# A change to a kernel

A Trainium2 kernel in raw Bass. Each change is traced through the code before it is run; then its result is given, and at the end why.

## The inputs

From the reference program:

~~~python
D_MODEL = 1024
BATCH = 1
SEQ = 512
DEPTH = 2
N_A_LAYERS = DEPTH // 2
N_B_LAYERS = DEPTH - N_A_LAYERS
D_FF = 4 * D_MODEL
NORM_EPS = 1e-6
NEG = -1e30
DIFF_HEAD_DIM = 64
DIFF_HEADS = D_MODEL // (2 * DIFF_HEAD_DIM)
Q_BLOCK = 128
REL_BUCKETS = 32
REL_MAX_DIST = 128
REL_HEADS = 2 * DIFF_HEADS
NSA_HEAD_DIM = 64
NSA_HEADS = D_MODEL // NSA_HEAD_DIM
NSA_KV_HEADS = 4
NSA_GROUP = NSA_HEADS // NSA_KV_HEADS
CMP_LEN = 32
CMP_STRIDE = 16
CMP_HIDDEN = 256
SLC_LEN = 64
SLC_TOPK = 16
SLC_FORCED_LOCAL = 2
FORCE_BONUS = 1e4
WINDOW = 512
NSA_Q_BLOCK = 32
NSA_IN_COLS = NSA_HEADS * NSA_HEAD_DIM + 3 * NSA_HEADS
KV_COLS = 6 * NSA_KV_HEADS * NSA_HEAD_DIM
N_A = DEPTH // 2
N_B = DEPTH - N_A
PLE_DIM = 256
EPS = 1e-6
ROPE_THETA = 10000.0
A_HEADS = 4
A_DQK = 128
A_DV = 256
A_QK = A_HEADS * A_DQK
A_VW = A_HEADS * A_DV
A_CONV = 4
A_CHUNK = 64
A_COLS = 2 * A_QK + 3 * A_VW + 2 * A_HEADS
B_KV_HEADS = 4
B_HD = 128
DILATED_GROUPS = ((128, 1), (512, 4), (2048, 16))
def setup_inputs(seed=0):
    out = dict(first_inputs(seed))
    for name, value in second_inputs(seed + 1).items():
        if name != "x":
            out[name + "_2"] = value
    return out
def setup_inputs(seed=0):
    import zlib
    import numpy as np
    out = dict(_drawn_inputs(seed))
    spreads = {}
    factors = {'attn_norm': 5.327,
     'mlp_norm': 2.79,
     'a_subln': 6.844,
     'kv_ada_b': 6.995,
     'kv_norm': 8.0,
     'cmp_pos': 4.37,
     'final_norm': 2.691,
     'norm_kv_2': 4.522,
     'knorm_2': 8.0,
     'norm_b_2': 4.578,
     'qnorm_b_2': 8.0,
     'ple_norm_2': 5.075}
    for name, (base, spread) in spreads.items():
        noise = np.random.default_rng([zlib.crc32(name.encode()), seed]).standard_normal(out[name].shape)
        drawn = base * np.exp(spread * noise) if base else spread * noise
        out[name] = __import__('jax').numpy.asarray(drawn.astype(out[name].dtype))
    for name, factor in factors.items():
        out[name] = (out[name] * factor).astype(out[name].dtype)
    return out
~~~

## The kernel

This version passes the check below. Parts that the changes do not touch are left out, as marked.

~~~python
import math
from contextlib import ExitStack
import numpy as np
import concourse.bass as bass
from concourse import mybir
F32 = mybir.dt.float32
F32R = mybir.dt.float32r
ALU = mybir.AluOpType
ACT = mybir.ActivationFunctionType
AX = mybir.AxisListType
P = 128
T = 512
D = 1024
KC = D // P
# ... lines 15 to 24 left out
LAM_INIT = 0.8 - 0.6 * math.exp(-0.3 * 0)
GRP = 4
NCMP = (T - 32) // 16 + 1
FF = 4 * D
# ... lines 29 to 31 left out
HALF0 = {}
_n = 0
for _name, _c in STREAM:
    HALF0[_name] = _n
    _n += _c
N_HALF = _n
ADA_ALL = 112
# ... lines 39 to 45 stand in the diff
    COL0[_name] = _n
    _n += _c
N_COLS = _n
EXP_LN = "natural_log_exp_and_others"
EXP_TANH = "exp_and_others"
def bucket_of(dist):
    n = np.maximum(dist, 0)
# ... lines 53 to 57 left out
def constants():
# ... lines 59 to 62 left out
    out = {"oh": oh, "ident": np.eye(P, dtype=np.float32)}
    q = np.arange(T).reshape(NT, P)[:, ::-1].T
# ... lines 65 to 87 left out
def lay_out(i):
    i = {k: np.asarray(v, dtype=None) for k, v in i.items()}
    c = constants()
    def columns(v):
        return v.reshape(-1, P).T
    kv = i["w_kv"].reshape(D, 6, GRP * HD)
    cmp1 = i["cmp_w1"].reshape(2, 2, 8, P, 256).transpose(0, 1, 3, 2, 4).reshape(2, 2, P, HALF)
    b_in = tiles(i["b_w_in"][0][:, :D])
    stream = [
# ... lines 97 to 99 left out
        tiles(i["w_in_a_2"][0][:, :4 * D]), tiles(i["w_out_a_2"][0]),
        tiles(i["w_ple_gate_2"][0]),
        tiles(i["w_kv_2"]), tiles(i["w_in_b_2"][0]), tiles(i["w_out_b_2"][0]),
        tiles(i["w_ple_gate_2"][1]),
    ]
    for (name, n), s in zip(STREAM, stream):
        assert s.shape == (n, P, HALF), (name, s.shape)
    c["ple"] = np.ascontiguousarray(i["w_ple_2"].reshape(2, 2, P, D).transpose(0, 2, 1, 3).reshape(2, P, HALF))
# ... lines 108 to 113 stand in the diff
    bg[:, 0:4] = i["b_gate_a_2"][0].reshape(2, 4)
    parts = {
        "attn_norm": i["attn_norm"], "mlp_norm": i["mlp_norm"], "kv_norm": i["kv_norm"], "final_norm": i["final_norm"],
# ... lines 117 to 123 stand in the diff
    c["x"] = np.ascontiguousarray(i["x"][0].T.reshape(KC, P, T).transpose(1, 0, 2))
    c["c"] = np.ascontiguousarray(i["c"])
    c["rel"] = np.ascontiguousarray(i["rel_bias"])
    c["lam"] = np.ascontiguousarray(i["a_lambda"])
    c["pos"] = np.ascontiguousarray(i["cmp_pos"].reshape(2, 16, P).transpose(2, 0, 1))
    w2 = i["cmp_w2"].reshape(2, 2, P, HD).transpose(2, 0, 1, 3)
    c["cw2"] = np.ascontiguousarray(np.concatenate([w2, w2], axis=3))
    c["gw"] = np.ascontiguousarray(i["b_w_in"][0][:, D:].reshape(KC, P, 48).transpose(1, 0, 2))
    gm = np.zeros((KC, P, 128), np.float32)
    gm[:, :, 0:4] = i["w_in_a_2"][0][:, 4 * D:4 * D + 4].reshape(KC, P, 4)
    gm[:, :, 32:36] = i["w_in_a_2"][0][:, 4 * D + 4:].reshape(KC, P, 4)
    c["gm"] = np.ascontiguousarray(gm.transpose(1, 0, 2))
    c["p"] = np.ascontiguousarray(i["p_2"][:, 0].transpose(0, 2, 1).reshape(2, 2, P, T).transpose(0, 2, 1, 3))
    return c
def place(nc, ctx):
# ... lines 139 to 142 left out
    K = 1024
# ... lines 144 to 152 left out
    def t(name, shape, region, off=0, dt=F32):
        o = reg[region] + off
        m[name] = nc.alloc_sbuf_tensor_at(name, shape, dt, offset=base + o)
        return m[name]
# ... lines 157 to 168 left out
    t("wH", [P, 2, HALF], "split", 0, F32R)
    t("wL", [P, 2, HALF], "split", 16 * K, F32R)
    t("tmp", [P, 3, T], "scr")
    t("rstd", [P, T], "scr", 6 * K)
    s("cols", [P, N_COLS])
    s("mods", [P, ADA_ALL])
    s("ident", [P, P])
# ... lines 176 to 183 stand in the diff
    t("ce", [P, D], "misc")
    s("mstage", [P, 16])
    t("oh", [33, 640], "misc", 4 * K)
    t("rb", [33, HEADS], "misc", 7 * K)
    t("frow", [HEADS, 640], "misc", 8 * K)
    t("bt", [P, HEADS, T], "bias")
    t("qT", [P, A_H, T], "hid")
    t("kT", [P, A_H, T], "hid", 16 * K)
    t("vA", [P, NT, D], "misc")
    t("sA", [P, 2, T], "scr")
    t("pA0", [P, 2, T], "scr", 4 * K)
    t("pA1", [P, 2, T], "ada")
    t("ptA", [P, 2, T], "ada", 4 * K)
    t("oA", [P, 2, 4, P], "ada", 8 * K)
    t("sqA", [P, P], "ada", 12 * K)
    s("nm", [P, 64])
    s("rs", [P, 64])
    s("cc", [P, 4, 4])
# ... lines 202 to 282 left out
def program(nc, d, out):
    ctx = ExitStack()
    with ctx:
        sb = place(nc, ctx)
        x, hH, hL, raw, wH, wL, tmp, rstd = (sb[n] for n in ("x", "hH", "hL", "raw", "wH", "wL", "tmp", "rstd"))
        cols, mods, ident, one = sb["cols"], sb["mods"], sb["ident"], sb["one"]
        bank = ctx.enter_context(nc.psum_tensor("bank", [P, 8, T], F32))
        fscr = nc.dram_tensor("bias_rows", (HEADS, 640), F32, kind="Internal").ap()
        sems = {}
        def sem(name):
            if name not in sems:
                sems[name] = ctx.enter_context(nc.semaphore(name))
            return sems[name]
# ... lines 296 to 299 left out
        ada_in = [sem(f"ada_in{i}") for i in range(4)]
        ada_used = sem("ada_used")
        par_in, x_in = sem("par_in"), sem("x_in")
# ... lines 303 to 305 left out
        first_e, cb_ready = sem("first_e"), sem("cb_ready")
        mod_ready = sem("mod_ready")
        f_mm, f_row, f_out, bt_in = sem("f_mm"), sem("f_row"), sem("f_out"), sem("bt_in")
        lam_s, lam_ready = sem("lam_s"), sem("lam_ready")
# ... lines 310 to 316 left out
        def col(name, c=0):
            return cols[:, COL0[name] + c:COL0[name] + c + 1]
        def mod(c):
            return mods[:, c:c + 1]
        def hi(act, n):
            act.wait_ge(raw_in[n % 2], 16 * (n // 2 + 1))
            if n >= 2:
                act.wait_ge(half_used, n - 1)
            act.activation(wH[:, n % 2, :], raw[:, n % 2, :], ACT.Copy).then_inc(w_hi, 1)
        def lo(dve, n):
            dve.wait_ge(w_hi, n + 1)
            dve.tensor_tensor(wL[:, n % 2, :], raw[:, n % 2, :], wH[:, n % 2, :].bitcast(F32),
                              ALU.subtract).then_inc(w_lo, 1)
# ... lines 330 to 341 left out
        def tile_mm(pe, a, n0, tok=False, hbase=None, between=None, halves=(0, 1), at=0):
            def block(j, kk, m):
                s, k = (n0 + j) % 2, 4 * j + kk
                if tok:
                    l = (hH[:, k, m * P:(m + 1) * P], hL[:, k, m * P:(m + 1) * P])
                    r = wpart(s, kk, 0, 512)
                else:
                    l, r = wpart(s, kk, m * P, P), (hH[:, k, :], hL[:, k, :])
                return three(pe, bank[:, 4 * (a % 2) + m, :], l, r, k == 0, k == KC - 1)
            acc_wait(pe, a)
            for j in halves:
                pe.wait_ge(w_lo, n0 + j + 1)
                if j == 1 and a in DONE0:
                    for m in range(4):
                        for kk in range(4):
                            last = block(j, kk, m)
                        if m < 3:
                            last.then_inc(m_done, 1)
                    last.then_inc(half_used, 1)
                    continue
                for kk in range(4):
                    if hbase is not None:
                        pe.wait_ge(h_lo, hbase + 4 * j + kk + 1)
                    for m in range(4):
                        last = block(j, kk, m)
                    if between and j == 1 and kk == at:
                        between()
                last.then_inc(half_used, 1)
# ... lines 370 to 383 left out
        def sq_act(act, s, xwait, chunks):
            for c in chunks:
                xwait(act, c)
                if c >= 3:
                    if c - 2 < SUMMED[s]:
                        act.wait_ge(sq_sum, SUM0[s] + c - 2)
                    else:
                        act.wait_ge(stat_mm, STAT0[s] + c - 2 - SUMMED[s] + 1)
                act.activation(sq_slot(c), x[:, c, :], ACT.Square).then_inc(sq_done, 1)
        def sq_dve(dve, s, chunks):
            for c in chunks:
                dve.wait_ge(sq_done, KC * s + c + 1)
                if c >= 2:
                    dve.wait_ge(sq_sum, SUM0[s] + c - 1)
                dve.tensor_tensor(sq_slot(0), sq_slot(0), sq_slot(c), ALU.add).then_inc(sq_sum, 1)
        def stats_pe(pe, s, next_a):
            acc_wait(pe, next_a)
            if s == 0:
                pe.wait_ge(ready, 5)
            o = bank[:, 4 * (next_a % 2), :]
            pe.wait_ge(sq_sum, SUM0[s] + SUMMED[s] - 1)
            pe.matmul(o, sb["mean"][:, :], sq_slot(0), start=True, stop=False)
            for c in range(SUMMED[s], KC):
                pe.wait_ge(sq_done, KC * s + c + 1)
                pe.matmul(o, sb["mean"][:, :], sq_slot(c), start=False, stop=c == KC - 1).then_inc(stat_mm, 1)
        def rstd_act(act, s, next_a):
            act.wait_ge(stat_mm, STAT0[s] + KC - SUMMED[s])
            act.activation(rstd[:, :], bank[:, 4 * (next_a % 2), :], ACT.Ln, bias=one[:, 1:2]).then_inc(ln_done, 1)
            act.wait_ge(ln_done, s + 1)
            act.activation(rstd[:, :], rstd[:, :], ACT.Exp, scale=-0.5).then_inc(rstd_done, 1)
        def apply_dve(dve, p, s, scale, shift, mid=None, chunks=range(KC)):
            def product(c):
                dve.scalar_tensor_tensor(out=tmp[:, c % 3, :], in0=x[:, c, :], scalar=scale(c), in1=rstd[:, :],
                                         op0=ALU.mult, op1=ALU.mult).then_inc(tmp_done, 1)
            def rest(c):
                dve.wait_ge(h_hi, KC * p + c + 1)
                if shift is None:
                    dve.tensor_tensor(hL[:, c, :], tmp[:, c % 3, :], hH[:, c, :].bitcast(F32),
                                      ALU.subtract).then_inc(h_lo, 1)
                else:
                    dve.scalar_tensor_tensor(out=hL[:, c, :], in0=tmp[:, c % 3, :], scalar=shift(c),
                                             in1=hH[:, c, :].bitcast(F32), op0=ALU.add,
                                             op1=ALU.subtract).then_inc(h_lo, 1)
            dve.wait_ge(rstd_done, s + 1)
            def slot_wait(c):
                if c >= 3:
                    dve.wait_ge(h_lo, KC * p + c - 2)
            for c in chunks[0:2]:
                slot_wait(c)
                product(c)
            for c in chunks:
                if c + 2 in chunks:
                    slot_wait(c + 2)
                    product(c + 2)
                rest(c)
                if c == 4 and mid:
                    mid(dve)
        def apply_act(act, p, shift, mid=None, chunks=range(KC)):
            for c in chunks:
                act.wait_ge(tmp_done, KC * p + c + 1)
                if shift is None:
                    act.activation(hH[:, c, :], tmp[:, c % 3, :], ACT.Copy).then_inc(h_hi, 1)
                else:
                    act.activation(hH[:, c, :], tmp[:, c % 3, :], ACT.Identity, bias=shift(c)).then_inc(h_hi, 1)
                if c == 3 and mid:
                    mid(act)
# ... lines 450 to 452 left out
        def sq_two_act(act, xwait, chunks):
# ... lines 454 to 463 left out
        def sq_two_dve(dve, chunks):
            for c in chunks:
                for e, slot in enumerate((sq_slot, sq_slot2)):
# ... lines 467 to 469 left out
                    dve.tensor_tensor(slot(0), slot(0), slot(c), ALU.add).then_inc(sq_sum, 1)
# ... lines 471 to 485 left out
        def root_act(act, s, bank_, dst, eps):
            act.wait_ge(stat_mm, STAT0[6])
            act.activation(dst, bank_, ACT.Ln, bias=eps).then_inc(ln_done, 1)
            act.wait_ge(ln_done, s + 1)
            act.activation(dst, dst, ACT.Exp, scale=-0.5).then_inc(rstd_done, 1)
        def xw_loaded(eng, c):
# ... lines 492 to 497 left out
        def residual_dve(dve, a, c0, gate, each=None):
            for m in range(4):
# ... lines 500 to 502 left out
                if gate is None:
                    dve.tensor_tensor(x[:, c0 + m, :], o, x[:, c0 + m, :], ALU.add).then_inc(freed, 1)
                    continue
                dve.scalar_tensor_tensor(out=x[:, c0 + m, :], in0=o, scalar=gate(c0 + m), in1=x[:, c0 + m, :],
                                         op0=ALU.mult, op1=ALU.add).then_inc(freed, 1)
        def ada_sum(dve, slot, dst):
            return dve.tensor_tensor_reduce(slot, slot, sb["cb"][:, :], 1.0, 0.0, ALU.mult, ALU.add, dst)
        def ada_slot(j):
            return sb["adab"][:, j % 4, :] if j % 4 < 3 else sb["adac"][:, :]
        def ada_dve(dve, k):
            j = k - ADA_FIRST
            dve.wait_ge(ada_in[j % 4], 16 * (j // 4 + 2))
            ada_sum(dve, ada_slot(j), mod(k)).then_inc(ada_used, 1)
        def ada_load(sp, k):
            j = k - ADA_FIRST
            if j >= 4:
                sp.wait_ge(ada_used, j - 3)
            sp.dma_start(ada_slot(j), d["ada"][k]).then_inc(ada_in[j % 4], 16)
        def load_half(sp, n):
            if n >= N_HALF:
                return
            if n >= 2:
                sp.wait_ge(w_lo, n - 1)
            sp.dma_start(raw[:, n % 2, :], d["wts"][n]).then_inc(raw_in[n % 2], 16)
        block = ctx.enter_context(nc.Block())
        A_TILE = {"a_in": 0, "a_out": 6, "mlp0": 8, "kv": 24, "b_in": 27, "b_out": 29, "mlp1": 31, "m_in": 47,
# ... lines 529 to 535 left out
        nm, rs, cc, ssq = sb["nm"], sb["rs"], sb["cc"], sb["ssq"]
# ... lines 537 to 625 left out
        def diff_dve(dve):
            dve.wait_ge(bt_in, 16)
            dve.wait_ge(lam_ready, 2)
# ... lines 629 to 638 left out
            def mix(v):
# ... lines 640 to 644 left out
                dve.reciprocal(c[:, 0:2], rs[:, 2 * v:2 * v + 2]).then_inc(p_inv, 1)
# ... lines 646 to 649 left out
                dve.scalar_tensor_tensor(out=pslot(2 * v, w), in0=pslot(2 * v + 1, w), scalar=c[:, 3:4],
                                         in1=pslot(2 * v, w), op0=ALU.mult, op1=ALU.add).then_inc(p_mix, 1)
            def square(v):
# ... lines 653 to 657 left out
                dve.tensor_tensor_reduce(sq[:, :], o, o, 1.0, 0.0, ALU.mult, ALU.add, ssq[:, v:v + 1]).then_inc(o_sq, 1)
# ... lines 659 to 671 left out
            def part(c):
                dve.wait_ge(y_hi, PART[c])
                dve.tensor_tensor(hL[:, c, :], qT[:, c, :], hH[:, c, :].bitcast(F32), ALU.subtract).then_inc(y_lo, 1)
            def tail(e):
                r, i = divmod(e, NT)
                dve.wait_ge(y_hi, LATE_TAIL[e])
                dve.scalar_tensor_tensor(
# ... lines 679 to 681 left out
                    op0=ALU.mult, op1=ALU.subtract).then_inc(y_lo, 1)
# ... lines 683 to 705 left out
        def diff_act(act):
            def exps(v):
                e, i, h, w = pair(v)
                for m in range(2):
# ... lines 710 to 713 left out
                    act.activation(pslot(u, w), sA[:, m, 0:w], ACT.Exp, bias=nm[:, u:u + 1], scale=-1.0,
                                   accum_out=rs[:, u:u + 1]).then_inc(p_exp, 1)
            def copy_out(v):
                e, i, h, w = pair(v)
                act.wait_ge(t_mm, v + 1)
                act.activation(ptA[:, v % 2, 0:w], bank[:, 2 + v % 2, 0:w], ACT.Copy).then_inc(t_out, 1)
            def copy_o(v):
# ... lines 721 to 726 left out
                act.activation(oA[:, e % 2, hq, :], o, ACT.Copy, scale=cc[:, v % 4, 0:1]).then_inc(o_out, 1)
            def rstds(e):
                r = ssq[:, 4 * e:4 * e + 4]
                act.wait_ge(o_sq, 4 * (e + 1))
                act.activation(r, r, ACT.Ln, bias=one[:, 1:2], scale=1.0 / P).then_inc(r_ln, 1)
                act.wait_ge(r_ln, e + 1)
                act.activation(r, r, ACT.Exp, scale=-0.5).then_inc(r_exp, 1)
            def part(c):
# ... lines 735 to 737 left out
                act.activation(hH[:, c, :], qT[:, c, :], ACT.Copy).then_inc(y_hi, 1)
            def tail(e):
                r, i = divmod(e, NT)
                act.wait_ge(y_t, e + 1)
                if r == 0:
                    act.activation(qT[:, 0:4, i * P:(i + 1) * P], last_first(bank[:, 7, :]), ACT.Copy,
                                   scale=one[:, 3:4]).then_inc(o_flat, 1)
                    return
                act.wait_ge(acc_free[1], 4 * 2 + i + 1)
                act.activation(hH[:, 4 * r:4 * r + 4, i * P:(i + 1) * P],
                               last_first(bank[:, 7, :]), ACT.Copy, scale=one[:, 3:4]).then_inc(y_hi, 1)
# ... lines 749 to 770 left out
        def mlp_pe(pe, layer, hbase):
            n0, a0, b0 = HALF0[f"mlp{layer}"], A_TILE[f"mlp{layer}"], 4 * KC * layer
            with pe.Fori(0, 4) as g:
                for q in range(4):
# ... lines 775 to 781 left out
                    for j in range(2):
# ... lines 783 to 791 left out
                        for kk in range(4):
                            k = 4 * j + kk
                            if q == 0:
                                pe.wait_ge(h_lo, hbase - KC + k + 1)
                            if q == 2:
                                pe.wait_ge(hid_lo, g * 8 + (b0 + k + 1))
# ... lines 798 to 800 left out
        def mlp_act(act, layer, s, next_a, finish):
            n0, a0, b0 = HALF0[f"mlp{layer}"], A_TILE[f"mlp{layer}"], 4 * KC * layer
            def hi_ahead(g, n):
                act.wait_ge(raw_in[n % 2], g * 64 + 16 * (n // 2 + 1))
                act.wait_ge(half_used, g * 8 + (n - 1))
                act.activation(wH[:, n % 2, :], raw[:, n % 2, :], ACT.Copy).then_inc(w_hi, 1)
# ... lines 807 to 826 left out
            def squares(g, q):
                if True:
                    st = (a0 + q) % 2
                    act.wait_ge(half_used, g * 8 + (n0 + 2 * q + 2))
                    if q == 1:
                        act.wait_ge(hid_lo, g * 8 + (b0 + 4))
# ... lines 833 to 840 left out
        def mlp_dve(dve, layer, s, finish):
            n0, a0, b0 = HALF0[f"mlp{layer}"], A_TILE[f"mlp{layer}"], 4 * KC * layer
            def lo_ahead(g, n):
                dve.wait_ge(w_hi, g * 8 + (n + 1))
                dve.tensor_tensor(wL[:, n % 2, :], raw[:, n % 2, :], wH[:, n % 2, :].bitcast(F32),
                                  ALU.subtract).then_inc(w_lo, 1)
            def ada_sums(g, q):
                for c in range(4 * q, 4 * q + 4):
                    dve.wait_ge(ada_in[c % 4], g * 64 + 16 * ((32 + c) // 4 + 2))
                    if c == 0:
                        dve.wait_ge(mst, g + 1)
                    ada_sum(dve, ada_slot(c), sb["mstage"][:, c:c + 1]).then_inc(ada_used, 1)
            def ada_close(g, at):
                dve.wait_ge(ada_used, g * 16 + 48)
                dve.tensor_tensor(mods[:, at(48)], sb["mstage"][:, :], cols[:, at(COL0["ada_b"] + 48)],
                                  ALU.add).then_inc(mst, 1)
            def hidden(g, q):
                for m in range(4):
                    dve.wait_ge(hid_hi, g * 8 + (b0 + 4 * q + m + 1))
                    dve.tensor_tensor(relu[:, m, :], relu[:, m, :], relu[:, m, :], ALU.mult).then_inc(hid_sq, 1)
                for m in range(4):
                    dve.wait_ge(hid_sq, g * 8 + (b0 + 4 * q + m + 1))
                    dve.tensor_tensor(aL[:, 4 * q + m, :], relu[:, m, :], aH[:, 4 * q + m, :].bitcast(F32),
                                      ALU.subtract).then_inc(hid_lo, 1)
# ... lines 865 to 910 left out
        def mlp_sp(sp, layer):
            n0 = HALF0[f"mlp{layer}"]
            with sp.Fori(0, 4) as g:
                for nn in range(8):
# ... lines 915 to 918 left out
                    if layer == 0:
                        for r in range(2):
                            c = 2 * nn + r
                            sp.wait_ge(ada_used, g * 16 + (32 + c - 3))
                            sp.dma_start(ada_slot(c),
                                         d["ada"][bass.ds(g * 16 + (48 + c), 1)].rearrange("o p n -> (o p) n"))\
                                .then_inc(ada_in[c % 4], 16)
        def second_tile(dve, s, a, gate, used):
            def each(m):
                if m >= 2:
                    sq_dve(dve, s, [m + 2])
                if m == 3:
                    sq_dve(dve, s, [6])
                bank_done(dve, DONE0[a], m, used)
            residual_dve(dve, a, 4, gate, each)
        def mod_cols(dve, c0, n, step):
            dve.tensor_tensor(mods[:, c0:c0 + n], mods[:, c0:c0 + n], cols[:, COL0["ada_b"] + c0:COL0["ada_b"] + c0 + n],
                              ALU.add).then_inc(mod_ready, 1)
            dve.wait_ge(mod_ready, step + 1)
        def mod_scale(dve, c0, gain):
            g = COL0[gain[0]] + gain[1]
            dve.scalar_tensor_tensor(out=mods[:, c0:c0 + KC], in0=mods[:, c0:c0 + KC], scalar=1.0,
                                     in1=cols[:, g:g + KC], op0=ALU.add, op1=ALU.mult).then_inc(mod_ready, 1)
# ... lines 942 to 971 stand in the diff
            for name in ("cw2", "pos", "gw", "cmask"):
                sp.dma_start(sb[name].ap(), d[name]).then_inc(par2_in, 16)
            for n in range(12, 16):
                if n < 14:
                    for k in range(4):
                        ada_load(sp, 40 + 4 * (n - 12) + k)
                load_half(sp, n + 2)
        def act_first(act):
            for name, dst in (("cols", cols[:, :]), ("ident", ident[:, :]), ("oh", sb["oh"][:, :]),
                              ("rel", sb["rb"][0:BUCKETS, :]), ("lam", None)):
                if name == "lam":
                    act.dma_start(sb["lamb"][:, :, :], d["lam"].to_broadcast([P, 4, HD])).then_inc(par_in, 16)
# ... lines 984 to 1003 stand in the diff
                hi(act, 2 * a + 2)
                if a < 3:
                    hi(act, 2 * a + 3)
                act.wait_ge(half_used, 2 * a + 2)
                for m in range(4):
                    o, freed = evac(act, a, m)
                    dst = blocks(qT[:, 4 * a + m, :]) if a < 2 else kT[:, 4 * (a - 2) + m, :]
                    act.activation(dst, last_first(o) if a < 2 else o, ACT.Copy).then_inc(freed, 1)
# ... lines 1012 to 1015 left out
            sq_act(act, 1, xw_evac(6), EARLY)
            hi(act, 16)
            sq_act(act, 1, xw_evac(6), LATE)
            rstd_act(act, 1, 8)
            act.wait_ge(mod_ready, 5)
            apply_act(act, 1, lambda c: mod(24 + c), lambda e: hi(e, 17))
            def finish(mid):
                act.wait_ge(mod_ready, 8)
                apply_act(act, 2, lambda c: mod(96 + c), mid)
            mlp_act(act, 0, 2, 24, finish)
        def dve_first(dve):
            for dst, value in ((sb["mean"][:, :], 1.0 / D), (one[:, 1:2], EPS), (sb["rb"][32:33, :], NEG),
                               (one[:, 0:1], EPS * EPS), (sb["mean_eps"][:, :], EPS / D)):
                dve.memset(dst, value).then_inc(ready, 1)
# ... lines 1030 to 1064 stand in the diff
                    ada_dve(dve, 16 + 3 * n + k)
            dve.wait_ge(ada_used, 24)
            mod_cols(dve, 16, 24, 2)
            mod_scale(dve, 32, ("mlp_norm", 0))
            diff_dve(dve)
            lo(dve, 14)
            dve.wait_ge(cb_back, 32)
# ... lines 1072 to 1074 left out
            residual_dve(dve, 6, 0, lambda c: mod(16 + c))
            lo(dve, 15)
            sq_dve(dve, 1, [1, 2, 3])
# ... lines 1078 to 1080 left out
            mod_cols(dve, 40, 8, 4)
            lo(dve, 16)
            second_tile(dve, 1, 7, lambda c: mod(16 + c), 16)
            dve.wait_ge(mod_ready, 5)
            apply_dve(dve, 1, 1, lambda c: mod(32 + c), lambda c: mod(24 + c), lambda e: lo(e, 17))
            def finish(mid):
                dve.wait_ge(mst, 5)
                mod_scale(dve, 104, ("kv_norm", 0))
                mod_scale(dve, 56, ("attn_norm", 8))
                mod_scale(dve, 80, ("mlp_norm", 8))
                dve.wait_ge(mod_ready, 8)
# ... lines 1092 to 1104 stand in the diff
            tile_mm(pe, 7, 14)
            stats_pe(pe, 1, 8)
            mlp_pe(pe, 0, 16)
        N_KV, N_C0, N_B0, N_C1, N_B1 = (HALF0[n] for n in ("kv", "cmp0", "b_in0", "cmp1", "b_in1"))
        f_ff, f_lo, v_one = sem("f_ff"), sem("f_lo"), sem("v_one")
        c_ev, c_sq, c_e, c_y = sem("c_ev"), sem("c_sq"), sem("c_e"), sem("c_y")
        c2_mm, kc_ev, vb_set, vb_ev = sem("c2_mm"), sem("kc_ev"), sem("vb_set"), sem("vb_ev")
# ... lines 1112 to 1114 left out
        def spread(act, a, dst, shift):
            for m in range(4):
                o, freed = evac(act, a, m)
                s, g = m // 2, 2 * (m % 2)
                for j in range(2):
                    act.activation(dst[0:HD, s, g + j, :], o[j * HD:(j + 1) * HD, :], ACT.Copy)
                act.activation(dst[HD:P, s, g, 0:T - shift], o[0:HD, shift:T], ACT.Copy)
                act.activation(dst[HD:P, s, g + 1, 0:T - shift], o[HD:P, shift:T], ACT.Copy).then_inc(freed, 1)
        def flat_dve(dve, s):
# ... lines 1124 to 1126 left out
            for dst in (fH, fF):
                dve.tensor_tensor(dst[:, :, :].rearrange("p l (g n) -> p l g n", g=GRP), src, pos,
                                  ALU.add).then_inc(f_ff, 1)
            dve.wait_ge(f_ff, 2 * s + 2)
            dve.tensor_tensor(fL[:, :, :], fF[:, :, :], fH[:, :, :].bitcast(F32), ALU.subtract).then_inc(f_lo, 1)
# ... lines 1132 to 1145 left out
        def gelu_act(act, s, n):
            act.wait_ge(half_used, n)
            act.wait_ge(vb_set, 1)
            for m in range(2):
                act.activation(gx[:, s, m, :].rearrange("p (g n) -> p g n", g=GRP)[:, :, 0:NCMP],
                               bank[:, m, 0:GRP * NCMP].rearrange("p (g n) -> p g n", g=GRP),
                               ACT.Copy).then_inc(c_ev, 1)
            act.wait_ge(c_sq, 4 * s + 4)
            act.activation(gt[:, :, :], gt[:, :, :], ACT.Exp).then_inc(c_e, 1)
        def gelu_dve(dve, s):
# ... lines 1156 to 1159 left out
            dve.tensor_scalar(gt[:, :, :], gt[:, :, :], 0.044715, 1.0, ALU.mult, ALU.add).then_inc(c_sq, 1)
# ... lines 1161 to 1166 left out
            dve.tensor_scalar(gt[:, :, :], gt[:, :, :], 1.0, None, ALU.add).then_inc(c_y, 1)
            dve.wait_ge(c_y, 3 * s + 1)
            dve.reciprocal(gt[:, :, :], gt[:, :, :]).then_inc(c_y, 1)
# ... lines 1170 to 1213 left out
        def q_hi_act(act, a):
            for m in range(4):
                o = bank[:, 4 * (a % 2) + m, :]
                for e in range(2):
                    half = slice(e * HD, (e + 1) * HD)
                    act.activation(blocks(qs[a - 27][half, 2 * m + e, :]), last_first(o[half, :]),
                                   ACT.Copy).then_inc(q_hi, 1)
# ... lines 1221 to 1229 left out
        def ks_act(act):
            for i in range(NT):
                c = slice(i * P, (i + 1) * P)
                act.activation(ksH[:, :, :, c], kd[:, :, :, c], ACT.Copy).then_inc(ks_hi, 1)
        def ks_dve(dve):
            for i in range(NT):
                c = slice(i * P, (i + 1) * P)
                dve.wait_ge(ks_hi, i + 1)
                dve.tensor_tensor(ksL[:, :, :, c], kd[:, :, :, c], ksH[:, :, :, c].bitcast(F32),
                                  ALU.subtract).then_inc(ks_lo, 1)
# ... lines 1240 to 1328 left out
        def nsa_dve(dve):
            def bias_max(u):
# ... lines 1331 to 1334 left out
                for n, part, c, b, r in parts(u):
                    dve.tensor_tensor_reduce(sB[:, u % 2, part], bank[:, u % 2, part], sb["bt"][:, 4 * g + r, T - w:T],
                                             -SCALE, BIG, ALU.add, ALU.min, nm[:, c:c + 1]).then_inc(n_max, 1)
            def spread4(a):
                return a.rearrange("p (h o) -> p h o", o=1).to_broadcast([P, 4, HD])
            def out_unit(i, g, b):
                ou = o_unit(i, g, b)
                k = 2 * (i * GRP + g) + b - 1
                if b > 0:
# ... lines 1344 to 1346 left out
                    dve.reciprocal(c.rearrange("p (h o) -> p h o", o=1), p65[:, :, HD:HD + 1]).then_inc(n_w, 1)
# ... lines 1348 to 1368 left out
                dve.tensor_tensor(o, o, t, ALU.add).then_inc(n_o, 1)
            tmp3 = sb["ot"][:, :].rearrange("p (h d) -> p h d", h=4)
            def c_mask(i):
# ... lines 1372 to 1375 left out
                for e in range(2):
                    dve.scalar_tensor_tensor(
                        out=s2[:, e], in0=bank[:, 6 + e, 0:256].rearrange("p (h n) -> p h n", n=32), scalar=SCALE,
                        in1=cmask[:, i, 0:32].rearrange("p (o n) -> p o n", o=1).to_broadcast([P, 8, 32]),
                        op0=ALU.mult, op1=ALU.add).then_inc(x_s, 1)
# ... lines 1381 to 1383 left out
                dve.tensor_tensor(sc[:, :, :], sc[:, :, :],
                                  cx[:, 0, :].rearrange("p (h o) -> p h o", o=1).to_broadcast([P, HEADS, 32]),
                                  ALU.subtract).then_inc(x_sub, 1)
            def c_norm(i):
                dve.wait_ge(x_exp, i + 1)
                dve.tensor_reduce(cx[:, 1, :], sc[:, :, :], AX.X, ALU.add).then_inc(x_sum, 1)
# ... lines 1390 to 1394 left out
                dve.reciprocal(c, cx[:, 1, :]).then_inc(x_w, 1)
                dve.wait_ge(x_w, 3 * i + 2)
                dve.tensor_tensor(c, c, gate[:, i, :, 0], ALU.mult).then_inc(x_w, 1)
            def tail(i):
                for r in range(2):
                    dve.wait_ge(y_hi, 8 + 2 * i + r + 1)
                    dve.tensor_tensor(hL[:, 4 * r:4 * r + 4, i * P:(i + 1) * P],
                                      last_first(bank[:, 6 + r, :]),
                                      hH[:, 4 * r:4 * r + 4, i * P:(i + 1) * P].bitcast(F32),
                                      ALU.subtract).then_inc(y_lo, 1)
# ... lines 1405 to 1424 left out
        def nsa_act(act):
            def exps(u):
                if u >= 2:
                    act.wait_ge(n_t, u - 1)
                for n, part, c, b, r in parts(u):
                    act.wait_ge(n_max, n + 1)
                    act.activation(pB[:, u % 2, part], sB[:, u % 2, part], ACT.Exp, bias=nm[:, c:c + 1],
                                   scale=-1.0).then_inc(n_exp, 1)
            def copy_out(u):
                w = len(UNITS[u][3]) * UNITS[u][2]
                act.wait_ge(n_t, u + 1)
                act.activation(ptB[:, u % 2, 0:w], bank[:, 2 + u % 2, 0:w], ACT.Copy).then_inc(n_pt, 1)
            def c_exp(i):
                act.wait_ge(x_sub, i + 1)
                act.activation(sc[:, :, :], sc[:, :, :], ACT.Exp).then_inc(x_exp, 1)
            def c_copy(i):
# ... lines 1441 to 1443 left out
                act.activation(ptc[:, :], bank[:, 6, :], ACT.Copy).then_inc(x_pt, 1)
            def tail(i):
                for r in range(2):
                    act.wait_ge(y_t, 8 + 2 * i + r + 1)
                    act.activation(hH[:, 4 * r:4 * r + 4, i * P:(i + 1) * P],
                                   last_first(bank[:, 6 + r, :]), ACT.Copy).then_inc(y_hi, 1)
# ... lines 1450 to 1473 left out
        def act_second(act):
            for a in (24, 25, 26):
# ... lines 1476 to 1481 left out
                else:
                    for m in range(4):
                        o, freed = evac(act, a, m)
                        act.activation(vB[:, m, :, 0:HD], o.rearrange("p (g d) -> p g d", d=HD),
                                       ACT.Copy).then_inc(freed, 1)
# ... lines 1487 to 1830 left out
        def m_core_act(act):
            def exps(h):
# ... lines 1833 to 1836 left out
                for j in range(NT):
                    act.activation(wt[:, h % 2, j, j * P:(j + 1) * P], negD[:, h, j, :], ACT.Exp,
                                   bias=aC[:, j, h:h + 1]).then_inc(l_e, 1)
                    if j + 1 < NT:
                        act.activation(wt[:, h % 2, j, (j + 1) * P:T], negM[:, h, (j + 1) * P:T], ACT.Exp,
                                       bias=aC[:, j, h:h + 1]).then_inc(l_e, 1)
# ... lines 1843 to 2214 left out
        def head_copy(act, t):
            a = HTILES[t]
            for m in range(4):
# ... lines 2218 to 2221 left out
                act.activation(rw[:, m, :], o, ACT.Copy).then_inc(hn_cp, 1)
                act.activation(sw[0:HD, m, :], o[HD:P, :], ACT.Copy).then_inc(hn_cp, 1)
                act.activation(sw[HD:P, m, :], o[0:HD, :], ACT.Copy).then_inc(hn_cp, 1)
# ... lines 2225 to 2228 left out
        def head_rstds(act, t):
            a = HTILES[t]
            for m in range(4):
# ... lines 2232 to 2235 left out
                act.activation(hr[:, e % 2, :], bank[:, 4 * (a % 2) + m, :], ACT.Ln, bias=one[:, 1:2],
                               scale=float(D // P)).then_inc(acc_free[a % 2], 1)
                act.wait_ge(acc_free[a % 2], 4 * (a // 2) + m + 1)
                act.activation(hr[:, e % 2, :], hr[:, e % 2, :], ACT.Exp, scale=-0.5).then_inc(hn_ex, 1)
# ... lines 2240 to 2246 left out
        def head_rope(dve, t):
            tab = sb["rpK"] if t == 0 else sb["rpQ"]
            for m in range(4):
# ... lines 2250 to 2254 left out
                dve.tensor_tensor(rw[:, m, :], rw[:, m, :], sw[:, m, :], ALU.add).then_inc(hn_y, 1)
# ... lines 2256 to 2370 left out
        def d_dve(dve):
# ... lines 2372 to 2398 left out
            def rest(h):
                dve.wait_ge(y_hi, 24 + h + 1)
                dve.tensor_tensor(hL[:, h, :], qD[:, h, :], hH[:, h, :].bitcast(F32), ALU.subtract).then_inc(y_lo, 1)
# ... lines 2402 to 2427 left out
        def d_act(act):
# ... lines 2429 to 2438 left out
            def inverse(h):
# ... lines 2440 to 2443 left out
                act.activation(r, bank[:, h % 2, :], ACT.Ln, scale=float(D)).then_inc(k_e, 1)
                act.wait_ge(k_e, 2 * h + 1)
                act.activation(r, r, ACT.Exp, scale=-1.0).then_inc(k_e, 1)
            def rounded(h):
                act.wait_ge(k_y, h + 1)
                act.activation(hH[:, h, :], qD[:, h, :], ACT.Copy).then_inc(y_hi, 1)
# ... lines 2450 to 2453 left out
            for m in range(4):
                act.activation(sb["hz"][:, m, :], bank[:, m, :], ACT.Sigmoid).then_inc(zz_e, 1)
            act.preload_act_table_set(EXP_LN)
            act.wait_ge(k_t, 1)
            act.activation(jr[:, 0, :], bank[0:4, 4, :], ACT.Copy).then_inc(k_ev, 1)
            act.wait_ge(k_b, 1)
            act.activation(rs[:, 0:32], bank[:, 6, 0:32], ACT.Copy).then_inc(k_bx, 1)
# ... lines 2461 to 2485 left out
        def act_fourth(act):
            sq_act(act, 7, lambda e, c: e.wait_ge(ple_x, c + 1), range(3, KC))
# ... lines 2488 to 2498 left out
            for m in range(4):
                o, freed = evac(act, 62, m)
                act.activation(vD[:, m, :], o, ACT.Copy).then_inc(freed, 1)
# ... lines 2502 to 2548 left out
        def pe_fourth(pe):
# ... lines 2550 to 2576 left out
            stats_pe(pe, 8, 69)
            ple_product_pe(pe, 1, 69, (2, 3))
            ple_pe(pe, 1, 69, N_G1, 72)
        act_eng, dve_eng = [], []
        @block.sync
        def _(sp):
            sp_first(sp)
            mlp_sp(sp, 0)
            sp_second(sp)
            sp_third(sp)
# ... lines 2587 to 2593 stand in the diff
            act_third(act)
            act_fourth(act)
        @block.vector
        def _(dve):
            dve_eng.append(dve)
            dve_first(dve)
            dve_second(dve)
# ... lines 2601 to 2619 left out
~~~

## The check

Each version is built for the chip and then run in the instruction-level simulator with its race detector on. The run must end, and the outputs must be finite and agree with the reference within bounds. A version can fail by a data race, a semaphore race, a deadlock, NaN or inf, wrong values, a read of memory that it has not written, or a refusal by the build. The simulator fills memory that was never written with NaN and refuses most reads of bytes that still belong to an earlier tile.

## Change 1, to the kernel above

~~~diff
--- before.py
+++ after.py
@@ -39,7 +39,7 @@
 ADA_FIRST = 16
 COLS = [("attn_norm", 16), ("mlp_norm", 16), ("kv_norm", 8), ("final_norm", 8), ("ada_b", 112), ("norm_a", 8),
         ("norm_kv", 8), ("norm_b", 8), ("ple_norm", 16), ("hnorm", 8), ("conv", 32), ("subln", 1),
-        ("knorm", 1), ("knorm_s", 1), ("qnorm", 1), ("qnorm_s", 1), ("b_gate", 2)]
+        ("knorm", 1), ("knorm_s", 1), ("qnorm", 1), ("qnorm_s", 1), ("b_gate", 2), ("c", KC)]
 COL0 = {}
 _n = 0
 for _name, _c in COLS:
@@ -108,6 +108,7 @@
     c["wts"] = np.ascontiguousarray(np.concatenate(stream))
     ada = np.concatenate([i["ada_w"][0].T, i["ada_w"][1].T, i["kv_ada_w"].T])
     c["ada"] = np.ascontiguousarray(ada.reshape(ADA_ALL, P, D))
+    c["adat"] = np.ascontiguousarray(i["ada_w"][0][:, :D].reshape(KC, P, 2, T).transpose(2, 1, 0, 3))
     def swapped(v):
         return np.concatenate([v[64:], v[:64]])
     bg = np.zeros((2, P), np.float32)
@@ -117,7 +118,7 @@
         "ada_b": np.concatenate([i["ada_b"].reshape(-1), i["kv_ada_b"]]), "norm_a": i["norm_a_2"],
         "norm_kv": i["norm_kv_2"], "norm_b": i["norm_b_2"], "ple_norm": i["ple_norm_2"], "hnorm": i["hnorm_a_2"],
         "conv": i["conv_a_2"][0], "subln": i["a_subln"], "knorm": i["knorm_2"], "knorm_s": swapped(i["knorm_2"]),
-        "qnorm": i["qnorm_b_2"], "qnorm_s": swapped(i["qnorm_b_2"][0]), "b_gate": bg,
+        "qnorm": i["qnorm_b_2"], "qnorm_s": swapped(i["qnorm_b_2"][0]), "b_gate": bg, "c": i["c"],
     }
     c["cols"] = np.ascontiguousarray(np.concatenate([columns(parts[n]) for n, _ in COLS], axis=1))
     assert c["cols"].shape == (P, N_COLS)
@@ -176,8 +177,9 @@
     s("mean", [P, P])
     s("mean_eps", [P, P])
     s("one", [P, 4])
-    t("ada0", [P, 8, D], "h")
     t("ada1", [P, 8, D], "hid")
+    t("adat", [P, 2, KC, T], "bias")
+    t("srow", [1, 2, T], "misc", 12 * K)
     t("adab", [P, 3, D], "ada")
     t("adac", [P, D], "misc")
     t("cb", [P, D], "ada", 12 * K)
@@ -942,30 +944,29 @@
         csave = nc.dram_tensor("silu_row", (1, D), F32, kind="Internal").ap()
         par2_in = sem("par2_in")
         c_saved, cb_back = sem("c_saved"), sem("cb_back")
-        ada_pre = sem("ada_pre")
+        ada_pre, sh_t = sem("ada_pre"), sem("sh_t")
+        silu_c = rs[:, 24:32]
         def sp_first(sp):
             sp.dma_start(sb["cb"][:, :], d["c"].to_broadcast([P, D])).then_inc(cb_back, 16)
             sp.dma_start(x[:, :, :], d["x"]).then_inc(x_in, 16)
-            for g in range(4):
-                sp.dma_start(sb[f"ada{g // 2}"][:, 4 * (g % 2):4 * (g % 2) + 4, :],
-                             d["ada"][4 * g:4 * g + 4].rearrange("k p n -> p k n")).then_inc(ada_in[g], 16)
-                if g == 3:
-                    sp.wait_ge(ada_in[1], 16)
-                    load_half(sp, 0)
-                    sp.wait_ge(ada_in[2], 16)
-                    load_half(sp, 1)
-            sp.wait_ge(ada_in[3], 16)
+            for e in range(2):
+                sp.dma_start(sb["ada1"][:, 4 * e:4 * e + 4, :],
+                             d["ada"][8 + 4 * e:12 + 4 * e].rearrange("k p n -> p k n")).then_inc(ada_in[e], 16)
+                load_half(sp, e)
+                sp.dma_start(sb["adat"][:, e, :, :], d["adat"][e]).then_inc(ada_in[2 + e], 16)
             sp.wait_ge(f_row, 2)
             sp.dma_start(fscr, sb["frow"][:, :]).then_inc(f_out, 16)
-            sp.wait_ge(f_out, 16)
+            sp.wait_ge(cb_ready, 1)
+            sp.dma_start(csave, sb["cb"][0:1, :]).then_inc(c_saved, 16)
             skewed = bass.AP(tensor=fscr.tensor, offset=0, ap=[[1, P], [640, HEADS], [1, T]])
-            sp.dma_start(sb["bt"][:, :, :], skewed).then_inc(bt_in, 16)
-            sp.wait_ge(cb_ready, 3)
-            sp.dma_start(csave, sb["cb"][0:1, :]).then_inc(c_saved, 16)
             for n in range(12):
                 load_half(sp, n + 2)
                 for k in range(max(3 * n - 1, 0), min(3 * n + 2, 24)):
                     ada_load(sp, 16 + k)
+                if n == 2:
+                    sp.wait_ge(f_out, 16)
+                    sp.wait_ge(f_mm, 4)
+                    sp.dma_start(sb["bt"][:, :, :], skewed).then_inc(bt_in, 16)
             sp.wait_ge(c_saved, 16)
             sp.wait_ge(y_lo, 8)
             sp.dma_start(sb["cb"][:, :], csave.to_broadcast([P, D])).then_inc(cb_back, 16)
@@ -984,20 +985,25 @@
                 else:
                     act.dma_start(dst, d[name]).then_inc(par_in, 16)
             act.wait_ge(cb_back, 16)
-            act.activation(sb["ce"][:, :], sb["cb"][:, :], ACT.Exp, scale=-1.0).then_inc(first_e, 1)
-            sq_act(act, 0, xw_loaded, range(KC))
-            rstd_act(act, 0, 0)
+            act.activation(sb["ce"][:, :], sb["cb"][:, :], ACT.Sigmoid).then_inc(first_e, 1)
+            act.wait_ge(par_in, 80)
+            act.activation(silu_c, cols[:, COL0["c"]:COL0["c"] + KC], ACT.Sigmoid).then_inc(first_e, 1)
+            act.preload_act_table_set(EXP_LN)
+            act.wait_ge(lam_s, 2)
+            act.activation(cc[:, 0, 2:4], cc[:, 0, 0:2], ACT.Exp).then_inc(first_e, 1)
             for r in range(2):
                 act.wait_ge(f_mm, r + 1)
                 w = (T, P)[r]
                 act.activation(sb["frow"][:, r * T:r * T + w], bank[0:HEADS, 6 + r, 0:w], ACT.Copy,
                                scale=1.0 / SCALE).then_inc(f_row, 1)
-            act.wait_ge(lam_s, 2)
-            act.activation(cc[:, 0, 2:4], cc[:, 0, 0:2], ACT.Exp).then_inc(first_e, 1)
-            hi(act, 0)
-            hi(act, 1)
-            act.wait_ge(mod_ready, 2)
-            apply_act(act, 0, lambda c: mod(c))
+            sq_act(act, 0, xw_loaded, range(KC))
+            rstd_act(act, 0, 0)
+            for e in range(2):
+                hi(act, e)
+                act.wait_ge(f_mm, 3 + e)
+                act.activation(sb["srow"][:, e, :], bank[0:1, 4, :], ACT.Copy).then_inc(f_row, 1)
+                act.wait_ge(mod_ready, 1 + e)
+                apply_act(act, 0, lambda c: mod(c), chunks=range(4 * e, 4 * e + 4))
             act.wait_ge(f_out, 16)
             act.wait_ge(lam_ready, 2)
             for a in range(4):
@@ -1030,35 +1036,39 @@
             dve.memset(sb["mstage"][:, :], 0.0).then_inc(mst, 1)
             dve.wait_ge(first_e, 1)
             ce, cb = sb["ce"][:, :], sb["cb"][:, :]
-            dve.tensor_scalar(ce, ce, 1.0, None, ALU.add).then_inc(cb_ready, 1)
-            dve.wait_ge(cb_ready, 1)
-            dve.reciprocal(ce, ce).then_inc(cb_ready, 1)
-            dve.wait_ge(cb_ready, 2)
             dve.tensor_tensor(cb, cb, ce, ALU.mult).then_inc(cb_ready, 1)
+            dve.wait_ge(par_in, 80)
+            dve.wait_ge(first_e, 2)
+            dve.tensor_tensor(silu_c, silu_c, cols[:, COL0["c"]:COL0["c"] + KC], ALU.mult).then_inc(cb_ready, 1)
+            for r in range(2):
+                l = sb["lamb"]
+                dve.tensor_tensor_reduce(l[:, 2 * r, :], l[:, 2 * r, :], l[:, 2 * r + 1, :], 1.0, 0.0,
+                                         ALU.mult, ALU.add, cc[:, 0, r:r + 1]).then_inc(lam_s, 1)
+            start = rs[:, 16:24]
+            dve.scalar_tensor_tensor(out=start, in0=cols[:, COL0["ada_b"] + 8:COL0["ada_b"] + 16], scalar=1.0,
+                                     in1=cols[:, COL0["attn_norm"]:COL0["attn_norm"] + KC], op0=ALU.add,
+                                     op1=ALU.mult).then_inc(cb_ready, 1)
+            dve.wait_ge(first_e, 3)
+            dve.tensor_tensor(one[:, 2:3], cc[:, 0, 3:4], cc[:, 0, 2:3], ALU.subtract).then_inc(lam_s, 1)
+            dve.wait_ge(lam_s, 3)
+            dve.tensor_scalar(one[:, 2:3], one[:, 2:3], -LAM_INIT, None, ALU.add).then_inc(lam_ready, 1)
+            dve.tensor_scalar(one[:, 3:4], col("subln"), 1.0 - LAM_INIT, None, ALU.mult).then_inc(lam_ready, 1)
+            sq_dve(dve, 0, range(1, 7))
             dve.wait_ge(cb_ready, 3)
-            sq_dve(dve, 0, range(1, 7))
-            for g in range(4):
-                if g == 3:
-                    dve.wait_ge(par_in, 80)
-                    for r in range(2):
-                        l = sb["lamb"]
-                        dve.tensor_tensor_reduce(l[:, 2 * r, :], l[:, 2 * r, :], l[:, 2 * r + 1, :], 1.0, 0.0,
-                                                 ALU.mult, ALU.add, cc[:, 0, r:r + 1]).then_inc(lam_s, 1)
-                    dve.wait_ge(first_e, 2)
-                    dve.tensor_tensor(one[:, 2:3], cc[:, 0, 3:4], cc[:, 0, 2:3], ALU.subtract).then_inc(lam_s, 1)
-                    dve.wait_ge(lam_s, 3)
-                    dve.tensor_scalar(one[:, 2:3], one[:, 2:3], -LAM_INIT, None, ALU.add).then_inc(lam_ready, 1)
-                    dve.tensor_scalar(one[:, 3:4], col("subln"), 1.0 - LAM_INIT, None, ALU.mult).then_inc(lam_ready, 1)
-                    lo(dve, 0)
-                dve.wait_ge(ada_in[g], 16)
-                for k in range(4):
-                    ada_sum(dve, sb[f"ada{g // 2}"][:, 4 * (g % 2) + k, :], mod(4 * g + k)).then_inc(ada_pre, 1)
-            lo(dve, 1)
-            dve.wait_ge(ada_pre, 16)
-            mod_cols(dve, 0, 16, 0)
-            mod_scale(dve, 8, ("attn_norm", 0))
-            dve.wait_ge(mod_ready, 2)
-            apply_dve(dve, 0, 0, lambda c: mod(8 + c), lambda c: mod(c))
+            for e in range(2):
+                dve.wait_ge(ada_in[e], 16)
+                for c in range(4 * e, 4 * e + 4):
+                    a = sb["ada1"][:, c, :]
+                    dve.tensor_tensor_reduce(a, a, cb, col("attn_norm", c), start[:, c:c + 1], ALU.mult, ALU.add,
+                                             mod(8 + c)).then_inc(ada_pre, 1)
+                lo(dve, e)
+                dve.wait_ge(sh_t, 1 + e)
+                b0 = COL0["ada_b"] + 4 * e
+                dve.tensor_tensor(mods[:, 4 * e:4 * e + 4], bank[:, 5, 4 * e:4 * e + 4], cols[:, b0:b0 + 4],
+                                  ALU.add).then_inc(mod_ready, 1)
+                dve.wait_ge(ada_pre, 4 * e + 4)
+                dve.wait_ge(mod_ready, e + 1)
+                apply_dve(dve, 0, 0, lambda c: mod(8 + c), lambda c: mod(c), chunks=range(4 * e, 4 * e + 4))
             for n in range(8):
                 lo(dve, n + 2)
                 for k in range(3):
@@ -1092,13 +1102,26 @@
                 apply_dve(dve, 2, 2, lambda c: mod(104 + c), lambda c: mod(96 + c), mid)
             mlp_dve(dve, 0, 2, finish)
         def pe_first(pe):
-            stats_pe(pe, 0, 0)
             pe.wait_ge(ready, 5)
             pe.wait_ge(par_in, 80)
             pe.matmul(bank[0:HEADS, 6, :], sb["rb"][:, :], sb["oh"][:, 0:T], start=True, stop=True).then_inc(f_mm, 1)
             pe.matmul(bank[0:HEADS, 7, 0:P], sb["rb"][:, :], sb["oh"][:, T:640], start=True, stop=True).then_inc(f_mm, 1)
-            for a in range(4):
-                tile_mm(pe, a, 2 * a, hbase=0 if a == 0 else None)
+            stats_pe(pe, 0, 0)
+            pe.wait_ge(cb_ready, 2)
+            for e in range(2):
+                pe.wait_ge(ada_in[2 + e], 16)
+                for k in range(KC):
+                    last = pe.matmul(bank[0:1, 4, :], silu_c[:, k:k + 1], sb["adat"][:, e, k, :], start=k == 0,
+                                     stop=k == KC - 1)
+                last.then_inc(f_mm, 1)
+                pe.wait_ge(f_row, 3 + e)
+                for c in range(4):
+                    last = pe.transpose(bank[:, 5, 4 * e + c:4 * e + c + 1], sb["srow"][:, e, c * P:(c + 1) * P],
+                                        ident[0:1, 0:1])
+                last.then_inc(sh_t, 1)
+                tile_mm(pe, 0, 0, hbase=0, halves=(e,))
+            for a in range(1, 4):
+                tile_mm(pe, a, 2 * a)
             diff_pe(pe)
             pe.wait_ge(y_lo, 8)
             tile_mm(pe, 6, 12, halves=(1,))
@@ -2587,7 +2610,7 @@
             sp_fourth(sp)
         @block.scalar
         def _(act):
-            act.preload_act_table_set(EXP_LN)
+            act.preload_act_table_set("sigmoid_and_others")
             act_eng.append(act)
             act_first(act)
             act_second(act)
~~~

### Trace

**1. The diff, hunk by hunk.**
- `COLS` gains `("c", KC)`, eight more columns of `cols`.
- `lay_out` gains `adat`, shaped (2, P, 8, 512), and `parts["c"]`.
- `place`: `ada0` goes. `adat` takes 32 KiB of "bias". `srow` [1,2,512] sits at "misc" + 12 KiB.
- Semaphore `sh_t` is new. `silu_c = rs[:, 24:32]`, `start = rs[:, 16:24]`.
- `sp_first`: loads reordered, three `ada_in` waits removed, the `bt` load moved to n == 2 behind `f_mm` 4, and the `csave` store moved behind `cb_ready` 1.
- `act_first`: Sigmoid replaces Exp, with a table preload, `srow` copies, and `apply_act` in halves.
- `dve_first`: reduces with pointer operands, a bank 5 read, and `apply_dve` in halves.
- `pe_first`: bias matmuls first, then row matmuls to bank 4, transposes to bank 5, and tile 0 in halves.
- The first table set becomes sigmoid.

**2. Layout and arithmetic.** `adat[e][p,k,n]` is W[128k+p, 512e+n]. `silu_c[:, k].T @ adat[:, e, k, :]` summed over k gives shift[512e+n]. Transpose c puts entries 128c..128c+127 of the row into column 4e+c, which is what `mods[:, 4e+c]` needs. `columns` lays `c` out by the same rule. For the scale, attn_norm·sum + (ada_b+1)·attn_norm equals (1+scale)·norm. The numbers agree.

**3. Are the aliased bytes safe?** `adat` is 2·8·512·4 = 32 KiB, the same as `bt` (16·512·4). The `bt` load waits `sp.wait_ge(f_mm, 4)`. Counts 1 and 2 are the bias matmuls, 3 and 4 the row matmuls, so both halves of `adat` have been read. `srow` covers misc 12 to 16 KiB and `frow` ends at 10.5 KiB. `vA` covers 16 KiB of misc but belongs to later tiles. `ce` shares misc 0 to 4 KiB with `adac`, whose first load is behind `cb_ready` 1, the product that reads `ce`. `csave` reads `cb` behind that same count, the last write to `cb` before the reload.

**4. PSUM banks.** Bank 4 for e=1 is written after PE waited `f_row` 3, ACT's copy for e=0. Bank 5 columns 4..7 are written after tile 0's first half waited `h_lo` 1..4, and DVE raised those after reading columns 0..3. Tile 1 writes banks 4..7 after `f_row` 4 and `h_lo` 8. Those cover ACT's reads of banks 6, 7 and 4 and DVE's second read of bank 5. Bank 0 gets tile 0 only after `h_lo` 1, which follows `rstd_done`. No conflict.

**5. Can it stop?** DVE's `first_e` 3 needs ACT's Exp, which needs `lam_s` 2. DVE raises that before waiting on 3. ACT's `f_mm` 4 needs PE past the first half of tile 0, which needs `w_lo` 1 and `h_lo` 4. ACT's `hi(act, 0)` and its first `apply_act` precede that wait. DVE's `lo(dve, 1)` needs `w_hi` 2, raised before ACT waits on `f_mm` 4. No cycle among the printed lines.

**6. `apply_dve` in halves.** Chunks 0..3: products 0, 1, 2, then 3 behind `h_lo` 1. Second half: chunk 4 in slot 1 waits `h_lo` 2, chunk 5 in slot 2 waits 3, chunk 6 waits 4, chunk 7 waits 5. Each count covers the slot's previous reader. `mod_ready` ends at 2, so `mod_cols(..., 2)` waiting for 3 still fits.

**7. New operands.** `tensor_tensor_reduce` takes two `[P,1]` fp32 pointer operands. The Trainium skill's Vector page on scalar operands lets two pointers share a dtype. Whether this builder method takes them is not printed. `start` is covered by `cb_ready` 3. `silu_c` is covered on PE by `cb_ready` 2. The transpose operands are `[1,128]` and `ident[0:1, 0:1]`, both at partition 0.

**8. Waits that left with the removed SP block.** The old code had SP wait on `ada_in[1]`, `ada_in[2]` and `ada_in[3]` at 16 before its first `ada_load`. The new code has no SP wait on any `ada_in`. Can a second DMA on one of these semaphores be in flight while the first is still unconfirmed?

First trip, n = 0: `load_half(sp, 2)` waits `w_lo` 1, then k runs over `range(max(-1, 0), 2)` = 0, 1. `ada_load(sp, 16)` has j = 0 and adds to `ada_in[0]`. `ada_load(sp, 17)` has j = 1 and adds to `ada_in[1]`. For j < 4, `ada_load` waits on nothing.

For `ada_in[0]`: `w_lo` 1 comes from `lo(dve, 0)`, after DVE's `dve.wait_ge(ada_in[e], 16)` with e = 0. Ordered.

For `ada_in[1]`: DVE's wait at 16 belongs to e = 1, after `lo(dve, 0)`, the second shift add and the first `apply_dve`. SP needs only `f_row` 2, `cb_ready` 1 and `w_lo` 1. Those rest on `par_in`, `cb_back`, `x_in`, `raw_in[0]` and `ada_in[0]`. None needs the load of `ada1[:, 4:8, :]`.

**9. Does another path order it?** That load and `ada_load(17)` are both issued from SP. The Trainium skill's DMA page says completion is not FIFO per issuing engine, and that two DMAs in flight on one semaphore let early completions of the later one fill the count of the earlier. So `ada_in[1] >= 16` on DVE can be reached with some increments from `ada1` and some from `adab[:, 1, :]`. DVE would then read `ada1` chunks 4..7 before they have landed. PE's wait does not help: `ada_in[2]` belongs to another DMA.

**10. The other two semaphores.** At n = 1, `load_half(sp, 3)` waits `w_lo` 2, then k = 2, 3, 4. `w_lo` 2 needs ACT's `hi(act, 1)`, which follows ACT's `f_mm` 3, which follows PE's wait on `ada_in[2]`. Ordered. `ada_load(sp, 19)`, j = 3, adds to `ada_in[3]`. PE waits on `ada_in[3]` only at e = 1, after the first half of tile 0, and `w_lo` 2 does not depend on that. This is a second case of the same shape.

**11. Elsewhere.** `raw_in` stays ordered: `load_half(2)` follows `w_lo` 1, which follows ACT's wait on `raw_in[0]`. From j = 4 on, `ada_used` j−3 implies the previous wait on that slot's semaphore.

**12. Weighing.** Values, layout, banks and progress hold. What breaks is `ada_in[1]`: the wait for 16 can be met by increments of two unordered DMAs, with `ada_in[3]` the same just after. The ordering is absent on every schedule, although typical timing would give right values. The forecast is a semaphore race, first at `ada_in[1]`. The remaining doubt is whether the detector treats one queue's DMAs as ordered.

Verdict before the run: it fails with a semaphore race (chance of passing: 23 in 100).

### Result

The version failed with a semaphore race.

~~~text
SemaphoreRace: DVE (I-3384) waits for semaphore $108 ada_in1 >= 16, which can be met by SP (I-175) (incremented it to 16) and also by SP (I-185) (incremented it to 32): on hardware the wait may pass after either.
~~~

## Trying a fix

Steps 8 and 9 found it: semaphore $108 is `ada_in1`, SP I-175 likely loads `ada1[:, 4:8, :]`, and SP I-185 is likely `ada_load(sp, 17)`. SP must confirm the first count before reusing the semaphore. Step 10's `ada_in[3]` needs the same wait before `ada_load(sp, 19)`.

~~~diff
--- before.py
+++ after.py
@@ -962,4 +962,6 @@
             for n in range(12):
                 load_half(sp, n + 2)
+                if n < 2:
+                    sp.wait_ge(ada_in[2 * n + 1], 16)
                 for k in range(max(3 * n - 1, 0), min(3 * n + 2, 24)):
                     ada_load(sp, 16 + k)
~~~

The trips n = 0 and n = 1 now wait for `ada_in[1]` and `ada_in[3]` at 16, so each second DMA follows the increments that the DVE and PE waits count. Both awaited loads are issued earlier and wait on no later SP work, so no cycle arises. No count or allocation changes. The remaining risk is a fault behind this one, such as a left-out alias of `adat` or `srow`, or an error in values. Chance of passing: 85 in 100.

The patched version passed the check.

The pass confirms that the two waits give the order that the detector asked for; the patched version was not run on a chip. The patch cures the fault. It gives up the overlap of `ada_load(sp, 16)` and `ada_load(sp, 18)` with the awaited loads, which the fault did not require. "SP must confirm the first count" is too strong: an increment ordered after DVE's wait would also be safe. The `ada_in[3]` wait was not tested alone.

## Why change 1 failed

The deciding rule is on the Trainium skill's DMA page: completion is not FIFO per issuing engine, and early engine completions of a later DMA can fill the count of an earlier one. Before the change, SP's own waits on `ada_in[1]`, `ada_in[2]` and `ada_in[3]` gave the order. A chip could be harmed: DVE might reduce `ada1` chunks that have not all landed, giving a wrong scale. The DMA page reports stale partitions from this pattern on trn2.

The trace in hindsight. The forecast was right, and steps 8, 9 and 10 decided it. One detail of step 8 is wrong: before DVE's wait on `ada_in[1]` with e = 1 stand `lo(dve, 0)`, the first shift add (e = 0) and the first `apply_dve`; the second shift add comes after that wait. The conclusion does not rest on it, since `w_lo` 1 is raised before that wait either way.

The result settles the doubt in step 12: the detector does not treat the increments of these two DMAs of one queue as ordered for this wait. The second case, `ada_in[3]` in step 10, is not in the message and follows from the code; the patched version adds a wait for it too. Step 7 left open whether the builder takes two pointer operands in `tensor_tensor_reduce`; the patched version keeps them and passed, which settles that it does. Step 5 covered only the printed lines, and the pass shows that the patched version runs to its end in the simulator.

To carry over. When loads are reordered and an issuing queue's waits are deleted, check for each reused DMA semaphore on which a wait counts the earlier DMA but not the next one that the path to issuing the next DMA on it comes after that wait, or after the increments which that wait counts. Being issued from the same queue does not supply that order.
